# A change to a kernel

A Trainium2 kernel in raw Bass. Each change is traced through the code before it is run; then its result is given, and at the end why.

## The inputs

From the reference program:

~~~python
D_MODEL = 1024
BATCH = 1
SEQ = 512
DEPTH = 2
HEAD_DIM = 64
GRID_W = 64
MEM_LEN = 256
Q_BLOCK = 128
ROPE_THETA = 10000.0
EPS = 1e-6
NEG = -1e30
A_HEADS = 8
A_KV_HEADS = 2
B_HEADS = 8
B_KV_HEADS = 2
B_WINDOW = 128
C_HEADS = 8
C_Q_RANK = 256
C_KV_RANK = 128
C_NOPE = 64
C_ROPE = 32
C_V = 64
D_HEADS = 8
D_WIN_R = 8
D_WIN_C = 16
X_HEADS = 4
X_HEAD_DIM = 128
D_FF = -(-8 * D_MODEL // (3 * 256)) * 256
AB_SIZES = (A_HEADS * HEAD_DIM, A_KV_HEADS * HEAD_DIM, A_KV_HEADS * HEAD_DIM,
            B_HEADS * HEAD_DIM, B_KV_HEADS * HEAD_DIM, B_KV_HEADS * HEAD_DIM)
CD_SIZES = (C_Q_RANK, C_KV_RANK, C_ROPE,
            D_HEADS * HEAD_DIM, D_HEADS * HEAD_DIM, D_HEADS * HEAD_DIM)
IN_AB = sum(AB_SIZES)
IN_CD = sum(CD_SIZES)
MIX_AB = (A_HEADS + B_HEADS) * HEAD_DIM
MIX_CD = C_HEADS * C_V + D_HEADS * HEAD_DIM
DEPTH_2 = 1
N_BRANCH = 3
MIX_W = D_MODEL // 2
RWKV_HEAD = 64
RWKV_HEADS = MIX_W // RWKV_HEAD
RWKV_DECAY_RANK = 64
RWKV_A_RANK = 64
RWKV_G_RANK = 128
def setup_inputs(seed=0):
    out = dict(first_inputs(seed))
    for name, value in second_inputs(seed + 1).items():
        if name != "x":
            out[name + "_2"] = value
    return out
def setup_inputs(seed=0):
    import zlib
    import numpy as np
    out = dict(_drawn_inputs(seed))
    spreads = {}
    factors = {'g_mix': 2.736,
     'g_qa': 8.0,
     'g_ka': 8.0,
     'sink_b': 8.0,
     'g_cq': 8.0,
     'g_ckv': 5.859,
     'rpb_d': 4.681,
     'g_xq': 4.938,
     'g_mem': 3.441,
     'norm_mix_2': 3.113,
     'rw_w_up_2': 3.531,
     'rw_a0_2': 5.598,
     'rw_k_k_2': 64.0,
     'rw_k_a_2': 8.0,
     'rw_ln_w_2': 42.718,
     'rw_ln_b_2': 45.898,
     's5_a_re_2': 64.0,
     's5_a_im_2': 38.792,
     's5_b_re_2': 55.264,
     's5_b_im_2': 55.472,
     's5_c_re_2': 55.024,
     's5_c_im_2': 55.2,
     's5_log_step_2': 40.088,
     's5_b_glu_2': 64.0,
     'gla_norm_2': 7.718,
     'norm_mem_2': 8.0,
     'norm_xattn_2': 8.0,
     'norm_ffn_2': 17.846,
     'ffn_conv_b_2': 18.183,
     'norm_final_2': 7.995}
    for name, (base, spread) in spreads.items():
        noise = np.random.default_rng([zlib.crc32(name.encode()), seed]).standard_normal(out[name].shape)
        drawn = base * np.exp(spread * noise) if base else spread * noise
        out[name] = __import__('jax').numpy.asarray(drawn.astype(out[name].dtype))
    for name, factor in factors.items():
        out[name] = (out[name] * factor).astype(out[name].dtype)
    return out
~~~

## The kernel

This version passes the check below. Parts that the changes do not touch are left out, as marked.

~~~python
from contextlib import ExitStack
from dataclasses import dataclass
from typing import Any, Callable
import numpy as np
import concourse.bass as bass
from concourse import mybir
ALU = mybir.AluOpType
ACT = mybir.ActivationFunctionType
AX = mybir.AxisListType
F32 = mybir.dt.float32
P = 128
S = 512
D = 1024
DT = D // P
# ... lines 15 to 25 left out
RING = 5
# ... lines 27 to 41 left out
MIX_ORDER = (0, 1, 2, 3, 4, 5, 6, 7, 8, 9, 12, 13, 10, 11)
# ... lines 43 to 90 left out
def put_first_block(w, a):
    m = a['w_in_ab'][0]
    pairs = head_pairs(64, 4)
# ... lines 94 to 121 left out
def put_second_block(w, a):
# ... lines 123 to 129 left out
    up = np.concatenate([a['gla_gk_up_2'][0], np.zeros((16, 256), np.float32)])
    w.put(pack_columns(np.concatenate([up] * 4), seq(0, 256)))
    w.align(UNIT_BLOCKS)
    mixed = np.concatenate([seq(r0 + P * m, P) for m in MIX_ORDER])
# ... lines 134 to 167 left out
    at, out = 0, {}
# ... lines 169 to 208 left out
    at, out = 0, {}
# ... lines 210 to 243 left out
    rows = lambda f, fill, sign: np.concatenate([pad(64, fill), sign * f(lat).T, pad(16, fill), f(lat).T, pad(16, fill)])
# ... lines 245 to 250 left out
    def up(self, n=1):
        self.total += n
        return self.sem, n
    def at(self, n):
        return self.sem, self.base + n
# ... lines 256 to 278 left out
def weave(*programs):
    due = [[next(p, None), n, p] for n, p in enumerate(programs)]
    due = [d for d in due if d[0] is not None]
    while due:
        first = min(due, key=lambda d: (d[0], d[1]))
        first[0] = next(first[2], None)
        if first[0] is None:
            due.remove(first)
class S5Tables:
# ... lines 288 to 299 left out
        for dst, src in ((self.small[:, :], self.net.s5_small_d), (self.big[:, :, :], self.net.s5_big_d)):
# ... lines 301 to 328 left out
        src = self.bb[:, j, :] if j < 2 else self.big[:, j - 2, :]
# ... lines 330 to 333 left out
        s, ps = self.s, self.net.ps
# ... lines 335 to 342 left out
    def dve(self, dve):
# ... lines 344 to 356 left out
        ts = lambda o, a, x, y, p, q: step(dve.tensor_scalar(o, a, x, y, p, q))
# ... lines 358 to 399 left out
            dve.tensor_tensor(part(self.bb[:, j, :]), part(self.bb[:, j, :]), tmp, op).then_inc(*s['mixed'].up())
            dve.wait_ge(*s['mixed'].at(j + 1))
            yield
        dve.tensor_scalar(self.big[:, 3, :], self.big[:, 3, :], -1.0, None, ALU.mult).then_inc(*s['mixed'].up())
# ... lines 404 to 417 left out
            dve.tensor_tensor(out, out, tmp, op).then_inc(*s['mixed'].up())
# ... lines 419 to 467 left out
def pair_bank(i):
    return 4 - 4 * (i % 2)
DOWN_KB = 60, 44, 93, 128
class Down:
    PAIRS = DT // 2
    def __init__(self, net, top, bottom, kb, gain=None, second=None, banks=None, heads=None, ready=None, ends=False):
        p, tag, half = net.place, net.names, top.shape[1]
        net.names += 1
        self.net, self.s, self.top, self.bottom, self.gain, self.second = net, net.s, top, bottom, gain, second
        self.banks, self.heads, self.ready = banks, heads, ready
# ... lines 478 to 480 left out
        self.ts, self.sums = p(f'hid_sums{tag}', [P, 3, half, 256], kb[0]), p(f'd_sums{tag}', [P, 2, 4, S], kb[1])
# ... lines 482 to 485 left out
        self.first = net.block_at // UNIT_BLOCKS
# ... lines 487 to 498 left out
    def fill(self, pe, step):
# ... lines 500 to 504 left out
        top, _ = net.pair_units(self.first, 0)
# ... lines 506 to 514 left out
    def pe(self, pe, between=None, before_last=None):
        net, s, ts, sums, first, n_chunks = self.net, self.s, self.ts, self.sums, self.first, len(self.chunks)
        top_x, bottom_x = self.top, self.bottom
        lo, hi = slice(0, 256), slice(256, 512)
        for g in range(n_chunks * (self.PAIRS - self.ends)):
            q, c = divmod(g, n_chunks)
            top, bottom = net.pair_units(first, g)
            sw, ks = self.sums_of(g), range(self.chunks[c].start, self.chunks[c].stop)
# ... lines 523 to 529 left out
            ready = {5: 1, 6: 2, 4: 3, 7: 4}
# ... lines 531 to 572 left out
        bank, j = self.LAST_AT[name]
        return self.net.ps[:, bank, 256 * j:256 * j + 256]
    def last_pair_pe(self, pe, banks):
        net, s, ts, first, chunks = self.net, self.s, self.ts, self.first, self.chunks
        lo, hi, q, ones, ps = slice(0, 256), slice(256, 512), self.PAIRS - 1, net.c('ones'), net.ps
# ... lines 578 to 589 left out
        for c in range(len(chunks)):
            g = base + c
            top, bottom = net.pair_units(first, g)
            sw = self.sums_of(g)
# ... lines 594 to 615 left out
        lo, hi, m, at = slice(0, 256), slice(256, 512), 2 * self.PAIRS - 2, self.last_region
        def add(t, part, y, signal='vec'):
# ... lines 618 to 690 left out
    def weight_sums(self, dve, g):
# ... lines 692 to 696 left out
        top, bottom = net.pair_units(self.first, g)
        c = self.chunks[g % n_chunks]
        net.sum_weights(dve, top, bottom, self.sums_of(g), c.stop - c.start, s['w_sum'])
    def rhs_sums(self, dve, c):
        k, x, y, ts, lo, hi = self.chunks[c], self.top, self.bottom, self.ts, slice(0, 256), slice(256, 512)
        self.net.sum_rhs(dve, [x[:, k, lo], x[:, k, hi], y[:, k, lo], y[:, k, hi]],
                         [x[:, k, hi], ts[:, 0, k, :], ts[:, 1, k, :], ts[:, 2, k, :]], self.s['t_sum'])
    def dve(self, dve, between=None):
# ... lines 705 to 771 left out
    def act(self, act, between=None):
# ... lines 773 to 786 left out
class MergeFill:
    BOTH, GATES = DT, DT // 2
    def __init__(self, net, ys, low, merged, sg, tmp, g, gate_rw, y_rw, sums):
        self.net, self.s, self.ps = net, net.s, net.ps
        self.ys, self.low, self.merged, self.sg, self.tmp, self.g = ys, low, merged, sg, tmp, g
        self.gate_rw, self.y_rw = gate_rw, y_rw
        self.s1, self.s2, self.s3 = (t[:, :] for t in sums)
        self.pairs, self.units = self.BOTH + self.GATES, []
# ... lines 795 to 863 left out
    def pe(self, pe):
        s, net = self.s, self.net
        for (kind, i), due in zip(self.items, self.due):
# ... lines 867 to 879 left out
            else:
# ... lines 881 to 883 left out
                for k in range(4):
# ... lines 885 to 887 left out
                    if i == 1 and k == 0:
                        pe.wait_ge(*s['w_c11'].at(self.pairs))
                    if i == 2 and k == 0:
                        pe.wait_ge(*s['w_c'].at(2 * self.pairs))
# ... lines 892 to 897 left out
    def act(self, act):
        s = self.s
        for (kind, i), due in zip(self.items, self.due):
            if kind == 'pair':
# ... lines 902 to 908 left out
                act.activation(out[:, 0, 0:256], self.ps[:, 5, 0:256], ACT.Sigmoid).then_inc(*s['w_c11'].up())
# ... lines 910 to 912 left out
                act.activation(rest, rest, ACT.Sigmoid).then_inc(*s['f_sig'].up())
# ... lines 914 to 929 left out
    def pair_sums(self, dve, p, part):
        s, net = self.s, self.net
        u = self.units[p]
        top, bottom = net.ring[:, u % RING, :], net.ring[:, (u + 1) % RING, :]
        a11, a12, a21, a22 = top[:, 0:512], top[:, 512:1024], bottom[:, 0:512], bottom[:, 512:1024]
        if part == 0:
            for n in (u, u + 1):
                dve.wait_ge(net.arrived[n % RING], 16 * (n // RING + 1))
            dve.wait_ge(*(s['w_p'].at(7 * p - 3) if p else net.pairs_done))
            dve.wait_ge(*(s['w_s2'].at(p) if p else net.t1_moved))
            dve.tensor_tensor(self.s1, a21, a22, ALU.add).then_inc(*s['vec'].up())
            self.s1_made = s['vec'].now()
            dve.tensor_tensor(self.s3, a11, a21, ALU.subtract).then_inc(*s['vec'].up())
        elif part == 1:
            if p:
                dve.wait_ge(*s['w_p'].at(7 * p))
            dve.wait_ge(*self.s1_made)
            dve.tensor_tensor(self.s2, self.s1, a11, ALU.subtract).then_inc(*s['w_s2'].up())
        else:
            dve.wait_ge(*s['w_s2'].at(p + 1))
            dve.tensor_tensor(self.s2, a12, self.s2, ALU.subtract).then_inc(*s['w_s4'].up())
    def dve(self, dve):
        s, ps, lo, hi = self.s, self.ps, slice(0, 256), slice(256, 512)
# ... lines 953 to 955 left out
        for (kind, i), due in zip(self.items, self.due):
            if kind == 'pair':
# ... lines 958 to 968 left out
                self.pair_sums(dve, i, 2)
# ... lines 970 to 980 left out
                follows = i + 1 < self.pairs and i + 1 != self.BOTH
                if follows:
                    yield steps[9] + 0.5
# ... lines 984 to 994 stand in the diff
            elif kind == 'rest':
                yield due[3] + 0.9
                self.merge(dve, 2 * self.BOTH - 1, 6, self.sg[:, 1, :], self.shaped(self.BOTH - 1))
                yield due[3] + 2.5
                for part in range(2):
                    self.pair_sums(dve, self.BOTH, part)
# ... lines 1001 to 1010 left out
        for wait, engine, dst, src in copies:
# ... lines 1012 to 1015 left out
        for wait, engine, dst, src in copies:
# ... lines 1017 to 1055 left out
class Net:
# ... lines 1057 to 1063 left out
        self.s.update((n, self.s[other]) for n, other in SHARED.items())
# ... lines 1065 to 1072 left out
        self.ring = self.buf(ctx, 'ring', [P, RING, UNIT_BLOCKS * P])
        self.vec = self.buf(ctx, 'vectors', [P, nv])
        self.cst = self.buf(ctx, 'constants', [P, ncst])
        self.ps = ctx.enter_context(nc.psum_tensor('ps', [P, 8, S], F32))
# ... lines 1077 to 1107 left out
                sync.wait_ge(self.s['used'].sem, u - RING + 1)
# ... lines 1109 to 1117 left out
        self.block_at += n
        return self.ring[:, u % RING, j * P:(j + n) * P]
    def release(self, mm):
# ... lines 1121 to 1128 stand in the diff
            mm = pe.matmul(out, w, r, start=(k == 0), stop=(k == len(rhs) - 1))
            if k == len(rhs) - 1:
                mm.then_inc(*signal.up())
            else:
                self.release(mm)
    def contract_steps(self, pe, out, rhs, signal, deferred=False):
        for k, r in enumerate(rhs):
            if deferred:
                pe.wait_ge(*self.s['prepared'].at(k + 1))
            w = self.next_block(pe)
            mm = pe.matmul(out, w, r, start=(k == 0), stop=(k == len(rhs) - 1))
            if k == len(rhs) - 1:
                mm.then_inc(*signal.up())
# ... lines 1142 to 1144 left out
    def group_steps(self, pe, bank, rhs, signal, deferred=False, ready='prepared'):
        for k, r in enumerate(rhs):
            if deferred:
                pe.wait_ge(*self.s[ready].at(k + 1))
# ... lines 1149 to 1152 left out
            if k == len(rhs) - 1:
                mm.then_inc(*signal.up())
# ... lines 1155 to 1158 left out
    def contract_tokens(self, pe, outs, lhs, n, signal, between=None):
        self.align(n)
        for k, tiles in enumerate(lhs):
# ... lines 1162 to 1164 left out
            for t, (out, l) in enumerate(zip(outs, tiles)):
                mm = pe.matmul(out, l, w, start=(k == 0), stop=(k == len(lhs) - 1))
                if k == len(lhs) - 1:
                    mm.then_inc(*signal.up())
# ... lines 1169 to 1183 left out
    def scale_tiles(self, dve, src, gain, dst, rs):
        for k in range(len(src)):
            dve.scalar_tensor_tensor(out=dst[k], in0=src[k], scalar=gain(k), in1=rs,
                                     op0=ALU.mult, op1=ALU.mult).then_inc(*self.s['prepared'].up())
    def residual_pe(self, pe, m, src, part=None):
        if m >= 4:
            pe.wait_ge(*self.s['x_add'].at(m - 3))
# ... lines 1191 to 1199 left out
    def residual_dve(self, dve, m, xsq):
        s = self.s
        dve.wait_ge(*s['x_p'].at(m + 1))
        dve.tensor_tensor(self.x[:, m, :], self.x[:, m, :], self.ps[:, m % 4, :], ALU.add).then_inc(*s['x_add'].up())
# ... lines 1204 to 1211 left out
    def residual_act(self, act, m, xsq):
        s = self.s
        act.wait_ge(*s['x_add'].at(m + 1))
# ... lines 1215 to 1233 left out
    def cross_inputs(self, out, mem, mem_d, g_mem, g_x, k, v, q, groups):
        s, ps, p = self.s, self.ps, self.place
# ... lines 1236 to 1313 left out
        sums, ts = p(f'q_sums{tag}', [P, 2, 4, S], 0), p(f'x_sums{tag}', [P, 4, 4, 256], 108)
        u, v3, p1 = (p(f'{n}{tag}', [P, 256], 24 + j) for j, n in enumerate(('q_u2', 'q_u3', 'q_p1')))
        self.align(UNIT_BLOCKS)
        first, n_pairs, lo, hi = self.block_at // UNIT_BLOCKS - 2, nh // 2, slice(0, 256), slice(256, 512)
        k_read, v_read = s['k_out'].at(nh), s['v_out'].at(nh // 2)
        bank = lambda i: 4 * (i % 2)
# ... lines 1320 to 1378 left out
    def attention(self, groups, kb, opened, evac, fill=None, weights=None, late=None):
        s, ps = self.s, self.ps
# ... lines 1381 to 1386 left out
        with ExitStack() as ctx:
# ... lines 1388 to 1515 left out
            def _(dve):
# ... lines 1517 to 1526 left out
                def peak(u):
                    p, qt = units[u]
                    gr, w = groups[p], width(u)
                    dve.wait_ge(*s['scored'].at(u + 1 - opened))
# ... lines 1531 to 1592 left out
    def pair_units(self, first, i):
        u = first + 2 * i
        return self.ring[:, u % RING, :], self.ring[:, (u + 1) % RING, :]
    def await_units(self, engine, first, i):
        for u in (first + 2 * i, first + 2 * i + 1):
            engine.wait_ge(self.arrived[u % RING], 16 * (u // RING + 1))
    def sum_weights(self, dve, top, bottom, out, n, signal):
        s, w = self.s, n * P
        a11, a12, a21, a22 = top[:, 0:w], top[:, 4 * P:4 * P + w], bottom[:, 0:w], bottom[:, 4 * P:4 * P + w]
        s1, s2, s3, s4 = (out[:, j, 0:w] for j in range(4))
        dve.tensor_tensor(s1, a21, a22, ALU.add).then_inc(*s['vec'].up())
        first = s['vec'].now()
# ... lines 1605 to 1608 left out
        dve.tensor_tensor(s4, a12, s2, ALU.subtract).then_inc(*signal.up())
    def sum_rhs(self, dve, b, t, signals):
        s = self.s
        b11, b12, b21, b22 = b
        t1, t2, t3, t4 = t
        for out, x, y in ((t1, b12, b11), (t2, b22, t1), (t4, b21, t2), (t3, t2, b11)):
# ... lines 1615 to 1621 stand in the diff
        bank = pair_bank(i) if bank is None else bank
        sw = sums[:, i % 2, :, :]
        lo, hi = slice(0, 256), slice(256, 512)
        a11, a12, a22 = (lambda k: half(top, k)), (lambda k: half(top, 4 + k)), (lambda k: half(bottom, 4 + k))
        sk = lambda j: (lambda k: half(sw[:, j, :], k))
        tk = lambda j: (lambda k: ts[:, j, k, :])
        self.await_units(pe, first, i + 1)
        if i >= 2:
            pe.wait_ge(*s['w_c11'].at(i - 1))
        p1, p6, p7, p5 = (0, a11, lambda k: h[:, k, lo], True), (1, sk(1), tk(1), True), (2, sk(2), tk(2), True), (3, sk(0), tk(0), True)
# ... lines 1632 to 1637 stand in the diff
                pe.wait_ge(*s['w_sum'].at(i + 1))
                if hold:
                    pe.wait_ge(*hold)
            if i == 0 and product in (p6, p7, p5, p4):
                pe.wait_ge(*s['t_sum'].at({p6: 2, p7: 3, p5: 1, p4: 4}[product]))
            if n == 2 and i >= 2:
                pe.wait_ge(*s['w_c'].at(2 * i - 2))
            if product is p2:
                if i:
                    pe.wait_ge(*s['w_u'].at(3 * i + 1))
                else:
                    pe.wait_ge(*s['w_p1'].at(1))
            if product in (p4, p3):
                pe.wait_ge(*s['w_u'].at(3 * i + (2 if product is p4 else 3)))
            for k in range(4):
                if i == 0 and product in (p1, p2):
                    pe.wait_ge(*s['prepared'].at(k + (1 if product is p1 else 5)))
                mm = pe.matmul(ps[:, bank + at, 0:256], w(k), x(k), start=start and k == 0, stop=k == 3, skip_group_check=not start)
                if k == 3:
                    mm.then_inc(*s['w_p'].up())
                elif n == 6 and k == 1:
                    self.unit_done(mm, first + 2 * i + 4)
        self.block_at = (first + 2 * i + 4) * UNIT_BLOCKS
        self.unit = first + 2 * i + 3
    def two_steps(self, pe, i, unit, sums, ts, banks, hold=0):
        s, ps, h = self.s, self.ps, self.h
        top, bottom = self.ring[:, unit % RING, :], self.ring[:, (unit + 1) % RING, :]
# ... lines 1665 to 1676 left out
        for n, (bank, part, w, x) in enumerate((p1, p6, p7, p5, p2, p4, p3)):
# ... lines 1678 to 1697 left out
    def two_sums(self, dve, i, unit, sums, part):
        s = self.s
        top, bottom = self.ring[:, unit % RING, :], self.ring[:, (unit + 1) % RING, :]
# ... lines 1701 to 1718 left out
        s, ps = self.s, self.ps
# ... lines 1720 to 1729 left out
        s, ps, (a, b) = self.s, self.ps, banks
# ... lines 1731 to 1749 left out
    def sums_up(self, dve, i, first, sums):
        if i >= 2:
            dve.wait_ge(*self.s['w_p'].at(7 * i - 7))
        self.await_units(dve, first, i + 1)
        top, bottom = self.pair_units(first, i + 1)
        self.sum_weights(dve, top, bottom, sums[:, i % 2, :, :], 4, self.s['w_sum'])
    def combine_first(self, dve, i, p1, u, v, c22, bank=None):
        s, ps = self.s, self.ps
# ... lines 1758 to 1767 left out
    def copy_first(self, act, i, p1, bank=None):
# ... lines 1769 to 1772 left out
        act.activation(p1, self.ps[:, pair_bank(i) if bank is None else bank, 0:256], ACT.Copy).then_inc(*s['w_p1'].up())
    def combine_last(self, dve, i, u, c21, c12, bank=None):
        s, ps = self.s, self.ps
# ... lines 1776 to 1780 left out
    def rhs_sums(self, dve, ts):
        s, h = self.s, self.h
        b11, b12, b21, b22 = h[:, 0:4, 0:256], h[:, 0:4, 256:512], h[:, 4:8, 0:256], h[:, 4:8, 256:512]
        t1, t2, t3, t4 = (ts[:, j, :, :] for j in range(4))
# ... lines 1785 to 1791 left out
    def residual_fill(self, src):
        def fill(pe, step):
            for m in ((0,), (1,), (2, 3))[step]:
                self.residual_pe(pe, m, src, 0)
# ... lines 1796 to 1802 stand in the diff
        pe.wait_ge(*self.s['x_add'].at(5))
        for k in range(DT):
            pe.wait_ge(*self.s['x_g'].at(k + 1))
            mm = pe.matmul(self.ps[:, 0, :], self.next_block(pe), hg[:, k, :], start=(k == 0), stop=(k == DT - 1))
            if k == DT - 1:
                mm.then_inc(*self.s['projected'].up())
            else:
                self.release(mm)
# ... lines 1811 to 1818 stand in the diff
            self.residual_act(act, m, xsq)
            act.activation(hg[:, m, :], self.x[:, m, :], ACT.Copy, scale=gain(m)).then_inc(*self.s['x_g'].up())
        self.root_act(act, 2)
    def plain_dve(self, dve, gain, xsq, ms, w, first, sums, ts):
# ... lines 1823 to 1825 left out
        self.sums_up(dve, 0, first, sums)
        self.root_dve(dve, 2, ms[:, :], w[:, :])
        self.scale_tiles(dve, self.tiles(self.x), gain, self.tiles(self.h), self.root[:, :])
        dve.wait_ge(*self.s['prepared'].now())
        self.rhs_sums(dve, ts)
# ... lines 1831 to 1836 left out
    def gated(self, src, gain, hid, down, beside=None):
        s, ps, p = self.s, self.ps, self.place
        tag = self.names
        self.names += 1
        sums, ts = p(f'w_sums{tag}', [P, 2, 4, S], 44), p(f'h_sums{tag}', [P, 4, 4, 256], 60)
        u, v, c12, c21, c22 = (p(f'{n}{tag}', [P, 256], 76 + j) for j, n in enumerate(('u2', 'u3', 'c12_', 'c21_', 'c22_')))
        sg, p1 = self.sumsq, p(f'p1_{tag}', [P, 256], 42)
        hg, xsq = p(f'x_gained{tag}', [P, DT, S], 12), p(f'g_xsq{tag}', [P, 2, S], 100)
        ms, w = p(f'g_mean{tag}', [P, S], 104), p(f'g_w{tag}', [P, S], 106)
        first = self.ffn_unit(src)
# ... lines 1847 to 1857 stand in the diff
                        beside.direct_products(pe)
            @block.scalar
            def _(act):
                other = beside.act(act) if beside else iter(())
                self.plain_act(act, xsq, gain, hg)
# ... lines 1863 to 1866 left out
                for i in range(FT - 1):
# ... lines 1868 to 1871 left out
                    act.activation(sg[:, 0:256], ps[:, pair_bank(i), 0:256], ACT.Silu).then_inc(*s['w_c11'].up())
# ... lines 1873 to 1876 left out
            def _(dve):
                self.plain_dve(dve, gain, xsq, ms, w, first, sums, ts)
                dve.wait_ge(*s['projected'].at(1))
                dve.tensor_tensor(sg[:, :], ps[:, 0, :], self.root[:, :], ALU.mult).then_inc(*s['prescaled'].up())
                dve.wait_ge(*s['projected'].at(2))
# ... lines 1882 to 1891 left out
                for i in range(FT - 1):
# ... lines 1893 to 1897 left out
                    else:
                        opened = self.open_down(dve, down)
# ... lines 1900 to 1911 left out
    def tiles(self, buf, n=None, first=0):
        return [buf[:, i, :] for i in range(first, n or buf.shape[1])]
    def heads_opening(self, q, k, v, groups):
        s, ps, p = self.s, self.ps, self.place
# ... lines 1916 to 1918 left out
        hg, xsq = p('x_gained_ab', [P, DT, S], 78), p('xsq_ab', [P, 2, S], 94)
        x_ms, x_w, swapped = p('x_mean_ab', [P, S], 98), p('x_w_ab', [P, S], 100), p('swapped_ab', [P, 3, S], 102)
        tiles = [(self.v('g_qa'), 0, q[:, i, :]) for i in range(4)] + [(self.v('g_ka'), 0, k[:, 0, :])]
# ... lines 1922 to 1935 left out
        with stage as block:
            @block.tensor
            def _(pe):
                def sums(m):
# ... lines 1940 to 1947 left out
                        self.contract(pe, ps[:, m % 2, :], self.tiles(hg), s['projected'], deferred=m == 0, ready='x_g')
# ... lines 1949 to 1956 left out
                for e in range(DT):
                    if e == 4:
                        pe.wait_ge(*s['rooted'].at(heads))
                        pe.wait_ge(*raw_ready(n - 1))
                        pe.wait_ge(*s['mixed'].at(heads))
# ... lines 1962 to 2024 left out
                    dve.tensor_tensor(dst, t1[:, :], t2[:, :], ALU.add).then_inc(*s['mixed'].up())
                def open_tile(m):
                    dve.wait_ge(*s['projected'].at(m + 1))
                    dve.tensor_tensor(raw[:, m % 3, :], ps[:, m % 2, :], self.root[:, :], ALU.mult).then_inc(*s['opened'].up())
# ... lines 2029 to 2070 left out
        rows = [slice(0, 64), slice(64, 128)]
# ... lines 2072 to 2088 left out
        rows = [slice(0, 64), slice(64, 128)]
# ... lines 2090 to 2101 left out
    def latent_inputs(self, down, q, k, v, qd, kd, vd, groups):
        s, ps, p = self.s, self.ps, self.place
        low, kr = p('low_c', [P, 3, S], 64), p('kr_c', [P, S], 70)
# ... lines 2105 to 2110 left out
        low_t, hg, hn = self.tiles(low), self.tiles(self.h), self.tiles(h)
# ... lines 2112 to 2117 left out
        with stage as block:
# ... lines 2119 to 2189 left out
            def _(act):
# ... lines 2191 to 2193 left out
                for i in range(3):
                    act.wait_ge(*s['l_out'].at(i + 1))
                    act.activation(sq[:, i, :], low[:, i, :], ACT.Square).then_inc(*s['c_sq'].up())
# ... lines 2197 to 2291 left out
    def first_block(self):
        self.s5_tables = S5Tables(self)
        src = self.mixer_ab()
        both, square = self.place('gain_both', [P, DT], 95), self.place('gain_square', [P, DT], 95.125)
        gains = [(lambda k: self.v('g_mix', DT + k),), (lambda k: both[:, k:k + 1], lambda k: square[:, k:k + 1])]
        for i in range(2):
            o = self.cross(src, self.mem_d, lambda k: self.v('g_mem', DT * i + k), lambda k: self.v('g_xq', DT * i + k), 4, P)
            hid = self.place(f'hid{i}', [P, FT, S], 0)
            self.gated(self.tiles(o), lambda k: self.v('g_ffn', DT * i + k), hid,
# ... lines 2301 to 2304 left out
        return self.down, both, square
    def rwkv_gates(self, at):
        s, ps = self.s, self.ps
# ... lines 2308 to 2314 stand in the diff
                    for read in self.shift_read[5]:
                        pe.wait_ge(*read)
# ... lines 2317 to 2334 stand in the diff
        s, ps = self.s, self.ps
        r, v = rkv[:, i, :], rkv[:, 8 + i, :]
        btok, ktok, vtok = tok
        chunks = [(j, c) for j in range(2) for c in range(NC)]
        crossed = [(j, c) for c in range(NC) for j in range(2)]
        rows = lambda p: slice(64 * p, 64 * p + 64)
# ... lines 2341 to 2360 left out
        def blocks(bank, lhs, rhs, signal, across=0):
            for j, c in chunks:
                mm = pe.matmul(ps[rows((c + across) % 2), bank, col(j, c)], lhs(j, c), rhs(j, c), start=True, stop=True)
            mm.then_inc(*signal.up())
# ... lines 2365 to 2446 left out
    def pair_act(self, act, i, at, b, tok, gap):
        s, ps = self.s, self.ps
# ... lines 2449 to 2496 left out
        s, ps = self.s, self.ps
# ... lines 2498 to 2586 left out
        s, ps = self.s, self.ps
        btok, ktok, vtok = tok
        rows = lambda p: slice(64 * p, 64 * p + 64)
# ... lines 2590 to 2629 left out
        s, ps = self.s, self.ps
# ... lines 2631 to 2636 left out
        s, ps = self.s, self.ps
        rows = lambda p: slice(64 * p, 64 * p + 64)
# ... lines 2639 to 2665 left out
        s, ps = self.s, self.ps
# ... lines 2667 to 2675 left out
        s, ps = self.s, self.ps
# ... lines 2677 to 2690 left out
        s, ps = self.s, self.ps
# ... lines 2692 to 2708 left out
    def rwkv_beside_merge(self, ys, rkv, low, merged):
        s, ps, p = self.s, self.ps, self.place
        sw, a = p('sw', [P, 4, S], 16), p('a_rw', [P, 4, S], 24)
        g, y = p('g_rw', [P, 4, S], 132), p('y_rwkv', [P, 4, S], 42)
        tok = [self.x[:, 0:4, :], self.x[:, 4:8, :], p('vtok', [P, 4, S], 94)]
# ... lines 2714 to 2718 left out
        gap, pair, period = 4.15, 38.75, 7
        begin = 16
        scan = begin + 4 * pair + 3
        out = scan + NC * period + 1
        def open_out(dve):
            self.mem_free = s['f_done'].at(3 * DT)
            ready = [s['f_add'].at(DT + i + 1) for i in range(DT)]
# ... lines 2726 to 2732 left out
        for i in range(4):
# ... lines 2734 to 2736 left out
            times += [t0 + 17.5 + gap * n + d for n in range(5) for d in (1.1, 3.1)]
            times += [t0 + 16.6 + 5 * gap, t0 + 16.9 + 5 * gap]
# ... lines 2739 to 2745 left out
        gates_pe, gates_act = self.rwkv_gates(0)
        with self.phase() as block:
            @block.tensor
            def _(pe):
                weave(gates_pe(pe, low[:, 0, :]),
                      *(self.pair_pe(pe, i, begin + pair * i, rkv, b, tok, gap) for i in range(4)),
# ... lines 2752 to 2758 stand in the diff
                weave(*(self.pair_dve(dve, i, begin + pair * i, rkv, sw, a, rkt, pc, b, gap) for i in range(4)),
                      self.scan_dve(dve, scan, period, sw, pc, st, sa, y),
                      self.out_dve(dve, out, y, sq, var, w, [rkv[:, 8 + i, :] for i in range(4)], g), fill.dve(dve))
# ... lines 2762 to 2770 left out
    def s5_inputs(self, down, both, square, t, u, y, qk, go, gd, v, m, z, o, cneg, phases):
        s, ps = self.s, self.ps
        dense = self.tiles(u) + self.tiles(qk) + self.tiles(go) + [gd[:, :]]
        h = self.tiles(self.h)
# ... lines 2775 to 2780 left out
        pairs = [(a, p) for a in range(2) for p in range(8)]
        rows = lambda g: slice(32 * (g % 4), 32 * (g % 4) + 32)
        with self.phase() as block:
# ... lines 2784 to 2789 left out
                            yield from self.group_steps(pe, 6 + i % 2, h, s['projected'])
                        else:
                            yield from self.contract_steps(pe, ps[:, 6 + i % 2, :], h, s['projected'], i == 4)
                    yield from self.token_steps(pe, [6, 7], h, s['projected'], s['freed'], len(dense) - 4)
# ... lines 2794 to 2831 left out
                third = self.contract_steps(pe, ps[:, 6, :], h, s['projected'], False)
# ... lines 2833 to 2852 left out
            def _(act):
# ... lines 2854 to 2864 left out
                for i, out in enumerate(dense):
                    if i < 4:
                        continue
                    act.wait_ge(*s['projected'].at(i + 1))
                    act.activation(out, ps[:, 6 + i % 2, :], ACT.Copy).then_inc(*s['freed'].up())
                for k in range(4):
                    act.wait_ge(*s['projected'].at(len(dense) + k + 1))
# ... lines 2872 to 2951 left out
                            dve.tensor_tensor(h[k], h[k], self.root[:, :], ALU.mult).then_inc(*s['prepared'].up())
# ... lines 2953 to 2983 left out
        first = self.block_at
# ... lines 2985 to 3008 left out
        s, ps = self.s, self.ps
        rows = lambda p: slice(64 * p, 64 * p + 64)
# ... lines 3011 to 3055 left out
        s, ps = self.s, self.ps
# ... lines 3057 to 3099 left out
    def gla_dve(self, dve, qk, zm, ab, cum, ep, en, pc, att, st, y, sq, ms, w, go):
        s, ps = self.s, self.ps
# ... lines 3102 to 3146 left out
        for i in range(4):
# ... lines 3148 to 3154 left out
            dve.tensor_tensor(y[:, i, :], y[:, i, :], go[:, i, :], ALU.mult).then_inc(*s['g_fin'].up())
    def gla_beside_rwkv(self, u, y_s5, y, qk, go, gd, v, rkv, low):
        s, ps, p = self.s, self.ps, self.place
        ts, pr, df = self.h_sums, p('shift', [P, 4, S + 1], 94), p('shift_diff', [P, 2, S], 104)
# ... lines 3159 to 3165 left out
        sums, t_of = [rw_sums[:, j, :] for j in range(4)], lambda j, k: ts[:, j, k, :]
        dst = [(self.tiles(rkv) + self.tiles(low))[m] for m in MIX_ORDER]
        pairs, lo, hi = len(dst) // 2, slice(1, 257), slice(257, 513)
        banks = lambda i: (6, 7) if i % 2 == 0 else (4, 5)
        slot = lambda n: n % 4
        begin = lambda i: 28.1 + 12.1 * (i - 1) if i else 2
        with self.phase() as block:
# ... lines 3173 to 3178 left out
            def _(pe):
                def shifted():
                    self.align(UNIT_BLOCKS)
                    self.shift_units = []
                    for i in range(pairs):
# ... lines 3184 to 3186 left out
                        if i == 1:
                            pe.wait_ge(*self.s5_shaped)
                            for j in range(4):
                                if j >= 2:
                                    pe.wait_ge(*s['s5_glu'].at(j - 1))
                                self.contract(pe, ps[:, 2 + j % 2, :], self.tiles(u), s['s5_out'])
                            yield begin(1)
# ... lines 3194 to 3198 left out
                        for k, _ in enumerate(self.two_steps(pe, i, self.shift_units[i], sums, t_of, banks(i))):
                            yield begin(i) + 0.865 * k
                weave(self.gla_pe(pe, qk, gd, v, att, kt, st, sq), shifted())
            @block.scalar
            def _(act):
                def shifted():
                    for i in range(pairs):
# ... lines 3206 to 3211 stand in the diff
                    yield 45
                    act.wait_ge(*self.h_summed)
                    act.activation(self.h[:, 0:4, 256:512], ts[:, 0, :, :], ACT.Copy).then_inc(*s['act'].up())
                    self.t1_moved = s['act'].now()
                def gates():
                    for i in range(4):
                        yield 20 + i
                        act.wait_ge(*s['s5_out'].at(i + 1))
                        act.activation(y_s5[:, i, :], ps[:, 2 + i % 2, :], ACT.Sigmoid,
                                       bias=self.v('b_glu', i)).then_inc(*s['s5_glu'].up())
                weave(self.gla_act(act, cum, ab, ep, en, kt, y, sq, ms, go), shifted(), gates(), moved())
            @block.vector
            def _(dve):
                def shifted():
                    dve.wait_ge(*s['pool'].at(1))
                    for part in range(2):
                        self.two_sums(dve, 0, self.shift_units[0], sums, part)
                    for i in range(pairs):
# ... lines 3230 to 3247 left out
                        for n in (2 * i, 2 * i + 1):
# ... lines 3249 to 3251 left out
                            dve.scalar_tensor_tensor(out=dst[n], in0=df[:, n % 2, :], scalar=self.v('mu', MIX_ORDER[n]),
                                                     in1=pr[:, slot(n), 1:S + 1], op0=ALU.mult, op1=ALU.add).then_inc(*s['mixed'].up())
                        if i == 0:
                            yield 21
                            for part in range(2):
                                self.two_sums(dve, 1, self.shift_units[1], sums, part)
# ... lines 3258 to 3262 left out
                def residual():
                    for k in range(DT):
                        yield 40.4 + 5 * k
# ... lines 3266 to 3273 stand in the diff
                               7: [s['w_c'].at(2 * last + 2)]}
            self.gla_read = s['g_ms'].at(4)
            @block.sync
            def _(sync):
                self.prefetch(sync)
    def conv_gated(self, src, gain, hid, down):
        s, ps, p = self.s, self.ps, self.place
        sums, ts = p('c_sums', [P, 2, 4, S], 44), p('c_h_sums', [P, 4, 4, 256], 60)
# ... lines 3282 to 3284 left out
        hg, xsq = p('c_gained', [P, DT, S], 12), p('c_xsq', [P, 2, S], 100)
        ms, w = p('c_mean', [P, S], 104), p('c_w', [P, S], 106)
        first = self.ffn_unit(src)
# ... lines 3288 to 3298 stand in the diff
                    t = FT * j + f
                    if f >= 2:
                        act.wait_ge(*s['mixed'].at(f - 1))
                    act.activation(cv[:, f % 2, j, :], xs[:, f % 2, j, :], ACT.Identity, bias=self.v('conv_b', t),
                                   scale=self.v('conv', 2 * 2 * FT + t)).then_inc(*s['scaled'].up())
                def gate(f):
                    act.wait_ge(*s['conv_gate'].at(f + 1))
                    if f >= 2:
                        act.wait_ge(*s['mixed'].at(f - 1))
                    act.activation(sg[:, f % 2, :], cv[:, f % 2, 0, :], ACT.Silu).then_inc(*s['gated'].up())
                self.plain_act(act, xsq, gain, hg)
# ... lines 3310 to 3313 left out
                for i in range(FT - 1):
# ... lines 3315 to 3322 left out
                    act.activation(xs[:, f % 2, 0, lo], ps[:, pair_bank(i), 0:256], ACT.Copy).then_inc(*s['w_c11'].up())
# ... lines 3324 to 3330 left out
            def _(dve):
                self.plain_dve(dve, gain, xsq, ms, w, first, sums, ts)
                for j in range(2):
                    dve.wait_ge(*s['projected'].at(j + 1))
# ... lines 3335 to 3351 left out
                def finish(f):
                    dve.wait_ge(*s['gated'].at(f + 1))
                    dve.wait_ge(*s['conv_up'].at(f + 1))
                    dve.tensor_tensor(hid[:, f, :], cv[:, f % 2, 1, :], sg[:, f % 2, :], ALU.mult).then_inc(*s['mixed'].up())
                for i in range(FT - 1):
# ... lines 3357 to 3361 left out
                    else:
                        opened = self.open_down(dve, down)
# ... lines 3364 to 3374 left out
    def second_block(self, down, both, square):
# ... lines 3376 to 3380 left out
        rkv, low = p('rkv', [P, 12, S], 50), p('low_rw', [P, 2, S], 74)
# ... lines 3382 to 3389 left out
    def finish(self, down):
        s = self.s
        ms, w, banks = self.place('end_mean', [P, S], 84), self.place('end_w', [P, S], 86), (0, 2)
        with self.phase() as block:
# ... lines 3394 to 3407 left out
            def _(sync):
                self.prefetch(sync)
                for n, part in enumerate((slice(0, 256), slice(256, 512))):
                    for k in range(DT):
                        sync.wait_ge(*s['prepared'].at(DT * n + k + 1))
# ... lines 3413 to 3439 left out
~~~

## The check

Each version is built for the chip and then run in the instruction-level simulator with its race detector on. The run must end, and the outputs must be finite and agree with the reference within bounds. A version can fail by a data race, a semaphore race, a deadlock, NaN or inf, wrong values, a read of memory that it has not written, or a refusal by the build. The simulator fills memory that was never written with NaN and refuses most reads of bytes that still belong to an earlier tile.

## Change 1, to the kernel above

~~~diff
--- before.py
+++ after.py
@@ -984,11 +984,11 @@
                     self.pair_sums(dve, i + 1, 0)
                 yield steps[13] + 0.9
                 dve.wait_ge(*s['w_p'].at(7 * i + 7))
+                if follows:
+                    self.pair_sums(dve, i + 1, 1)
                 dve.tensor_tensor(b_lo, a_hi, ps[:, 7, lo], ALU.add).then_inc(*s['w_c'].up())
                 dve.wait_ge(*s['w_c'].at(2 * i + 1))
                 dve.tensor_tensor(a_hi, a_hi, ps[:, 7, hi], ALU.add).then_inc(*s['w_c'].up())
-                if follows:
-                    self.pair_sums(dve, i + 1, 1)
                 if own:
                     yield max(own[3] + 0.9, steps[13] + 2.9)
                     self.merge(dve, 2 * i, 6, self.sg[:, 0, :], self.shaped(i))
@@ -1121,8 +1121,10 @@
         if self.s['used'].total < self.unit:
             mm.then_inc(*self.s['used'].up(self.unit - self.s['used'].total))
     unit = stage = 0 - 1
-    def contract(self, pe, out, rhs, signal, deferred=False, ready='prepared'):
+    def contract(self, pe, out, rhs, signal, deferred=False, ready='prepared', between=None):
         for k, r in enumerate(rhs):
+            if between and k == len(rhs) - 2:
+                between()
             if deferred:
                 pe.wait_ge(*self.s[ready].at(k + 1))
             w = self.next_block(pe)
@@ -1615,7 +1617,17 @@
             if out is not t1 and out is not t3:
                 dve.wait_ge(*signals.now())
             dve.tensor_tensor(out, x, y, ALU.subtract).then_inc(*signals.up())
-    def products_up(self, pe, i, first, sums, ts, h, hold=None, bank=None, middle=None):
+    def first_product(self, pe, first, h):
+        s = self.s
+        self.await_units(pe, first, 1)
+        top = self.pair_units(first, 1)[0]
+        pe.wait_ge(*s['x_add'].at(DT))
+        for k in range(4):
+            pe.wait_ge(*s['prepared'].at(k + 1))
+            mm = pe.matmul(self.ps[:, pair_bank(0), 0:256], top[:, k * P:(k + 1) * P], h[:, k, 0:256], start=(k == 0), stop=(k == 3))
+            if k == 3:
+                mm.then_inc(*s['w_p'].up())
+    def products_up(self, pe, i, first, sums, ts, h, hold=None, bank=None, middle=None, opened=False):
         s, ps = self.s, self.ps
         top, bottom = self.pair_units(first, i + 1)
         half = lambda w, k: w[:, k * P:(k + 1) * P]
@@ -1632,6 +1644,8 @@
         p2, p4, p3 = (0, a12, lambda k: h[:, 4 + k, lo], False), (2, a22, tk(3), False), (3, sk(3), lambda k: h[:, 4 + k, hi], False)
         for n, product in enumerate((p1, p6, p7, p5, p2, p4, p3) if i else (p1, p2, p6, p7, p5, p4, p3)):
             at, w, x, start = product
+            if opened and n == 0:
+                continue
             if middle and n == 4:
                 middle()
             if n == 1:
@@ -1796,7 +1810,7 @@
         return fill
     def ffn_unit(self, src):
         return -(-(self.block_at + (DT - 2) * len(src)) // UNIT_BLOCKS)
-    def plain_pe(self, pe, src, hg):
+    def plain_pe(self, pe, src, hg, first):
         for m in range(DT):
             self.residual_pe(pe, m, src, 1 if m < 4 else None)
         self.align(UNIT_BLOCKS)
@@ -1811,8 +1825,8 @@
             if k == 3:
                 self.root_pe(pe, 2)
         pe.wait_ge(*self.s['x_add'].at(6))
-        self.contract(pe, self.ps[:, 1, :], self.tiles(hg), self.s['projected'])
-        pe.wait_ge(*self.s['x_add'].at(DT))
+        self.contract(pe, self.ps[:, 1, :], self.tiles(hg), self.s['projected'],
+                      between=lambda: self.first_product(pe, first, self.h))
     def plain_act(self, act, xsq, gain, hg):
         act.preload_act_table_set('natural_log_exp_and_others')
         for m in range(DT):
@@ -1847,11 +1861,11 @@
         with self.phase() as block:
             @block.tensor
             def _(pe):
-                self.plain_pe(pe, src, hg)
+                self.plain_pe(pe, src, hg, first)
                 for i in range(FT - 1):
                     if i == 1:
                         pe.wait_ge(*s['freed'].at(1))
-                    self.products_up(pe, i, first, sums, ts, self.h, s['s5_bt'].at(i - 13) if beside and 14 <= i <= 18 else None)
+                    self.products_up(pe, i, first, sums, ts, self.h, s['s5_bt'].at(i - 13) if beside and 14 <= i <= 18 else None, opened=i == 0)
                     if beside and 12 <= i < 16:
                         beside.transposed(pe, i - 12)
                     if beside and i == 16:
@@ -2308,7 +2322,7 @@
         def pe_(pe, lw):
             for m in range(8):
                 yield at + 0.9 * m
-                pe.wait_ge(*s['r_low'].at(2))
+                pe.wait_ge(*self.low_ready)
                 if m == 0:
                     pe.wait_ge(*self.gla_read)
                 if m == 4:
@@ -2317,18 +2331,14 @@
                 if m >= 5:
                     pe.wait_ge(*s['r_ranked'].at(m - 4))
                 self.contract(pe, ps[:, m % 5, :], [lw], s['r_rank'])
-        def act_(act, low, sw, a):
+        def act_(act, sw, a):
             yield at
-            for ready in self.low_mixed:
-                act.wait_ge(*ready)
-            act.activation(low[0:64, 0, :], low[0:64, 0, :], ACT.Tanh).then_inc(*s['r_low'].up())
-            act.activation(low[:, 1, :], low[:, 1, :], ACT.Sigmoid).then_inc(*s['r_low'].up())
             for m in range(8):
                 yield at + 1 + 0.9 * m
                 i, (dst, bias) = m // 2, ((sw, 'w0'), (a, 'a0'))[m % 2]
                 act.wait_ge(*s['r_rank'].at(m + 1))
-                if m == 1:
-                    act.wait_ge(*self.gla_gated)
+                if m % 2:
+                    act.wait_ge(*self.gla_gated[i])
                 act.activation(dst[:, i, :], ps[:, m % 5, :], ACT.Sigmoid, bias=self.v(bias, i)).then_inc(*s['r_ranked'].up())
         return pe_, act_
     def pair_pe(self, pe, i, at, rkv, b, tok, gap):
@@ -2752,7 +2762,7 @@
                       self.scan_pe(pe, scan, period, rkv, sw, a, tok, rkt, st, sa), self.out_pe(pe, out, y, sq), fill.pe(pe))
             @block.scalar
             def _(act):
-                weave(gates_act(act, low, sw, a), *(self.pair_act(act, i, begin + pair * i, b, tok, gap) for i in range(4)),
+                weave(gates_act(act, sw, a), *(self.pair_act(act, i, begin + pair * i, b, tok, gap) for i in range(4)),
                       self.scan_act(act, scan, period, y), self.out_act(act, out, y, sq, var), fill.act(act))
             @block.vector
             def _(dve):
@@ -3206,6 +3216,11 @@
                         if i:
                             yield begin(i) + 3.5
                             self.two_act(act, i, p1[:, :], None, banks(i), 0)
+                        if i == pairs - 1:
+                            yield begin(i) + 5
+                            for m, rows, f in ((12, 64, ACT.Tanh), (13, P, ACT.Sigmoid)):
+                                act.wait_ge(*s['mixed'].at(MIX_ORDER.index(m) + 1))
+                                act.activation(low[0:rows, m - 12, :], low[0:rows, m - 12, :], f).then_inc(*s['r_low'].up())
                         yield begin(i) + 8.7
                         self.two_act(act, i, None, pr[:, slot(2 * i), lo], banks(i), 1, s['mixed'].at(2 * i - 2) if i >= 2 else None)
                 def moved():
@@ -3266,8 +3281,8 @@
                         dve.scalar_tensor_tensor(out=self.x[:, k, :], in0=self.x[:, k, :], scalar=self.v('g_final', k),
                                                  in1=self.sumsq[:, :], op0=ALU.mult, op1=ALU.mult).then_inc(*s['x_scaled'].up())
                 weave(residual(), self.gla_dve(dve, qk, zm, ab, cum, ep, en, pc, att, st, y, sq, ms, w, go), shifted(), gated())
-            self.low_mixed = [s['mixed'].at(MIX_ORDER.index(m) + 1) for m in (12, 13)]
-            self.gla_gated = s['g_fin'].at(4)
+            self.low_ready = s['r_low'].at(2)
+            self.gla_gated = [s['g_fin'].at(i + 1) for i in range(4)]
             last = pairs - 1
             self.x_final, self.pairs_done = s['x_scaled'].now(), s['w_p'].at(7 * last + 4)
             self.shift_read = {5: [s['w_c11'].at(last), s['w_c'].at(2 * last)], 6: [s['w_c11'].at(last + 1)],
@@ -3288,11 +3303,11 @@
         with self.phase() as block:
             @block.tensor
             def _(pe):
-                self.plain_pe(pe, src, hg)
+                self.plain_pe(pe, src, hg, first)
                 for i in range(FT - 1):
                     if i == 1:
                         pe.wait_ge(*s['copied'].at(2))
-                    self.products_up(pe, i, first, sums, ts, self.h)
+                    self.products_up(pe, i, first, sums, ts, self.h, opened=i == 0)
             @block.scalar
             def _(act):
                 def scaled(f, j):
~~~

### Trace

1. The hunks, in order.
   - `MergeFill.dve`: `pair_sums(dve, i + 1, 1)` moves ahead of the two bank 7 adds. It touches `s1`, `s2`, `w_s2`, `w_c`.
   - `contract`: gains `between`, called at `k == len(rhs) - 2`.
   - `first_product` is new: four matmuls into bank 4, one `w_p` increment. `products_up` gets `opened`, which skips n = 0.
   - `plain_pe`: takes `first`; the `x_add.at(DT)` wait moves into `first_product`. `gated` and `conv_gated` pass `first` and `opened=i == 0`.
   - `rwkv_gates`: PE waits `low_ready`; the Tanh and Sigmoid on `low` leave; `gla_gated` becomes a list used at odd m.
   - `gla_beside_rwkv`: Tanh and Sigmoid enter the ACT program at the last pair. `low_ready` and the `g_fin` list are saved.

2. `pair_sums` part 1 with p = i+1 waits `w_p.at(7 * p)` = 7i+7, the value just awaited, and then `s1_made`, recorded by part 0 earlier on DVE. For i = 0 that is 7 in both places. Can it overwrite `s2` under a matmul? All seven products of pair i are complete at 7i+7. Its output is `s2` and its increment is on `w_s2`; the two adds keep their `w_c` numbers, 2i+1 and 2i+2. No new input comes from PE, so no cycle forms. `follows` was already computed above. The move delays `w_c` slightly.

3. `first_product` against n = 0 of `products_up`. For i = 0 the order begins with p1 = `(0, a11, h[:, k, lo], True)`; bank is `pair_bank(0)` = 4. The new matmuls use `ps[:, 4, 0:256]`, `top[:, k*P:(k+1)*P]` from `pair_units(first, 1)[0]`, and `h[:, k, 0:256]`, with start at k = 0 and stop at k = 3. These are the same operands, and `self.h` is what both callers pass. One `w_p` increment is made early and one is skipped, so p2 still makes the second. The `prepared.at(k+1)` waits are copied. The n = 1 wait on `w_sum` and p2's wait on `w_p1.at(1)` lie beyond the `continue` and remain.

4. Does the early call disturb the open group in bank 1? The Trainium skill's PSUM page says a first matmul clears the written bits of its own 2 KiB bank and quadrants. Bank 4 is not bank 1, so contraction steps 6 and 7 continue to accumulate on steps 0 to 5.

5. Was bank 4 free that early? `residual_pe` pairs with reads at `m % 4`, banks 0 to 3; the contractions use banks 0 and 1. `root_pe` is called with bank 2. In any case `prepared.at(1)` follows `root_dve` and `scale_tiles` reading `self.root`, hence the root chain is finished. The later pair's bank 0 is still guarded by `freed` or `copied` at i = 1.

6. Can PE now deadlock on `prepared` before `projected` reaches 2? DVE runs `sums_up`, `root_dve`, `scale_tiles`, `rhs_sums`, and only afterwards `projected.at(1)` and `.at(2)`. `root_pe` is issued at k = 3 of the first contraction, before the second begins. All eight `x_add` come from residual work, whose PE part is issued above. ACT's `residual_act` and gained tiles likewise precede its main loop. No cycle appears.

7. Ring units: `top[:, 0:512]` and `512:1024` make a unit eight blocks. The contractions use units first and first+1; pair 0 is first+2 and first+3. Loading first+3 needs `used` ≥ first+3-5+1 = first-1, so it does not need first+1 released. DVE's `sums_up` already awaited both units before `prepared`. `first_product` leaves `block_at` and `unit` alone, so `release` after k = 6 counts as it did. The products read their unit long before `unit_done` at n = 6.

8. The new ACT work on `low`. `MIX_ORDER.index(12)` = 10 and `index(13)` = 11, giving `mixed` 11 and 12. The list `dst` maps n = 10 to `low[:, 0]` and n = 11 to `low[:, 1]`. Both are written by the `scalar_tensor_tensor` that increments `mixed`, so the waits cover the writes. With `pairs` = 7 the branch is i = 6; n = 10, 11 belong to pair 5. Partitions 0 to 63 get Tanh, all 128 Sigmoid, in place in SBUF, as before.

9. Could this block ACT for ever? `mixed` 12 needs pair 5's second `two_act`, issued on ACT one iteration earlier. The next `two_act` of pair 6 already needs `mixed.at(10)`. The new wait is issued at begin(6)+5 = 88.6+5 = 93.6, against begin(5)+8.7 = 85.2 for pair 5's ACT output. The DVE yield for the mix is left out; a cycle would need GLA work on DVE ahead of `mixed` 12 that depends on ACT work after 93.6. Nothing printed shows one.

10. `low_ready = s['r_low'].at(2)` is taken in the phase that increments it, so its base is that phase's. `gla_read` is carried over a phase in the same form and its value is absolute. Whether `SHARED` aliases `r_low` with a name used in this phase is left out.

11. PE formerly got, through `r_low` in the next phase, the completion of all old ACT work. What does it lose now? Only ACT operations after 93.6. The `gates` readers of banks 2 and 3 are at 20 to 23, ahead of the new increments. The GLA reads end with the `g_ms.at(4)` wait at m = 0. Bank 4 at m = 4 has `shift_read[5]`, `w_c11.at(6)` and `w_c.at(12)`: all of pair 5 on banks 4, 5. Pair 6 is on banks 6, 7, outside `m % 5`. The losses appear covered.

12. ACT writes. Previously m = 0 wrote `sw[:, 0]` without `g_fin`, and m = 1 awaited all four. Now m = 1, 3, 5, 7 await `g_fin` 1 to 4, each before `a[:, i]`. `g_fin` i+1 marks the read of `go[:, i, :]`. The writes `sw[:, 1..3]` at 18 to 24 KiB now see one to three `g_fin` less. They still follow `r_rank`, which follows `g_ms.at(4)` on PE. The placements of `go`, `qk`, `w` are left out; a per-tile wait only suits `go` lying under `a`, and `qk` is finished by `g_ms`. If `w` lay under `sw` a race would result, but no line shows it.

13. The riskiest accesses are the `sw` and `a` writes, closed as far as printed by `gla_gated[i]` and the `r_rank` chain behind `gla_read`. The early product is closed by `prepared`, `await_units` and separate banks. No certain fault emerges; the forecast is a pass, with a data race over reused SBUF as the main alternative.

Verdict before the run: it passes the check (chance of passing: 75 in 100).

### Result

The version passed the check.

## Why change 1 passed

A near version failed with a data race:

~~~text
RaceCondition: Single-core race (core 0)
READ(ring) without proper synchronization with prior op WRITE(ring) that updates unit_arrived1 to 144, but this READ only waited on unit_arrived1 >= 128. The prior op is SDMA packets on HWDGE queue of SP (qSPDynamicHW) engines 0,1,2,3,4,5,6,7,8,9,10,11,12,13,14,15 (#54 on engine 0).
Prior Instruction I-4276 :  SP DMACopy wait:S[used]>=37 out=[dt.float32@ring_set+1024:[[5120, 128], [1, 1024]]] in=[dt.float32@stream_dram_set+5373952:[[1024, 128], [1, 1024]]] queue=qSPDynamicHW mode=Copy oob_is_err=True cce_op=AluOpType.bypass single_packet=False ant_dge_precooked=True  update:S[unit_arrived1]+=16
[cut]
~~~

From that version to this one:

~~~diff
--- before.py
+++ after.py
@@ -1620,6 +1620,6 @@
     def first_product(self, pe, first, h):
         s = self.s
-        self.await_units(pe, first, 0)
-        top = self.pair_units(first, 0)[0]
+        self.await_units(pe, first, 1)
+        top = self.pair_units(first, 1)[0]
         pe.wait_ge(*s['x_add'].at(DT))
         for k in range(4):
~~~

`first_product` could most easily have broken on its choice of ring unit. It runs inside the second contraction of `plain_pe`, before k = 6. The first contraction has then used up unit `first`, and PE has released it. Pair 0 of `products_up` reads `pair_units(first, i + 1)`, that is units first+2 and first+3. The early product must therefore use index 1, as `self.await_units(pe, first, 1)` and `top = self.pair_units(first, 1)[0]` do.

The near version used index 0. Its message fits unit 36 as `first`. The read waited only for `unit_arrived1 >= 128`, which is unit 36 (slot 1, 16 · 8). The write raises it to 144, which is unit 41 in the same slot. Its wait `S[used]>=37` is 41 - 5 + 1, the value reached once unit 36 is released. The message does not print the reading instruction, so a `first_product` matmul is the likely one. The rule is in the code's prefetch wait and `await_units`: a unit may be read only between its arrival and its release.

With index 1 the unit would be 38. Reloading its slot 3 means unit 43 and needs `used` at 39, and this pair's own `unit_done` comes only at n == 6. Operands, bank 4 and the single `w_p` increment equal the skipped n = 0 product.

The trace in hindsight. The forecast was right. Steps 3 and 7 decided the risk that the near run exposes: step 3 matches the unit, operands and count with the skipped product, and step 7 places the contractions on first and first+1, pair 0 on first+2 and first+3, with release at n = 6. Step 13 instead ranked the `sw` and `a` writes as riskiest; the near run does not concern them. 

Steps 9, 10 and 12 rested on left-out lines: the DVE yield for the mix, `SHARED`, and the placements of `go`, `qk` and `w`. The pass settles these for the simulator: no race or deadlock was reported there. Behaviour on a chip is not run.

To carry over. When a product is hoisted into an earlier contraction over a ring of streamed weights, check that its unit index equals that of the skipped product and that this unit is awaited and not yet released at the new place.
